# A change to a kernel

A Trainium2 kernel in raw Bass. Each change is traced through the code before it is run; then its result is given, and at the end why.

## The inputs

From the reference program:

~~~python
D_MODEL = 2048
BATCH = 1
SEQ = 256
DEPTH = 1
CHUNK = 64
N_META = 16
LEAD_PAD = CHUNK - N_META
Q_BLOCK = 128
MIX_WIDTH = D_MODEL
RET_WIDTH = MIX_WIDTH // 2
MLA_WIDTH = MIX_WIDTH - RET_WIDTH
RET_HEADS = 8
RET_HEAD_DIM = RET_WIDTH // RET_HEADS
MLA_HEADS = 8
MLA_V_DIM = MLA_WIDTH // MLA_HEADS
MLA_NOPE_DIM = 128
MLA_ROPE_DIM = 64
Q_LORA = 512
KV_LORA = 256
MLA_QK_DIM = MLA_NOPE_DIM + MLA_ROPE_DIM
D_FF = 4 * D_MODEL
ROPE_BASE = 10000.0
EPS = 1e-6
IN_SIZES = [RET_WIDTH, RET_WIDTH, RET_WIDTH, RET_WIDTH, Q_LORA, KV_LORA, MLA_ROPE_DIM]
IN_WIDTH = int(sum(IN_SIZES))
IN_SPLITS = [int(v) for v in np.cumsum(IN_SIZES)[:-1]]
kernel_name = "hymba_retention_mla_streaming_block"
_drawn_inputs = setup_inputs
def setup_inputs(seed: int = 0) -> dict:
    key = jax.random.key(seed)
    ks = jax.random.split(key, 16)
    f32 = jnp.float32
    def w(k, shape, fan_in):
        return jax.random.normal(k, shape, f32) * (fan_in ** -0.5)
    def gain(k, shape):
        return 1.0 + 0.02 * jax.random.normal(k, shape, f32)
    return {
        "x": jax.random.normal(ks[0], (BATCH, SEQ, D_MODEL), f32),
        "meta_tokens": jax.random.normal(ks[1], (N_META, D_MODEL), f32),
        "norm_mix_g": gain(ks[2], (DEPTH, D_MODEL)),
        "w_in": w(ks[3], (DEPTH, D_MODEL, IN_WIDTH), D_MODEL),
        "ret_out_g": gain(ks[4], (DEPTH, RET_WIDTH)),
        "q_norm_g": gain(ks[5], (DEPTH, Q_LORA)),
        "w_uq": w(ks[6], (DEPTH, Q_LORA, MLA_HEADS * MLA_QK_DIM), Q_LORA),
        "kv_norm_g": gain(ks[7], (DEPTH, KV_LORA)),
        "w_uk": w(ks[8], (DEPTH, KV_LORA, MLA_HEADS * MLA_NOPE_DIM), KV_LORA),
        "w_uv": w(ks[9], (DEPTH, KV_LORA, MLA_HEADS * MLA_V_DIM), KV_LORA),
        "mla_out_g": gain(ks[10], (DEPTH, MLA_WIDTH)),
        "w_o": w(ks[11], (DEPTH, MIX_WIDTH, D_MODEL), MIX_WIDTH),
        "norm_mlp_g": gain(ks[12], (DEPTH, D_MODEL)),
        "w_up": w(ks[13], (DEPTH, D_MODEL, D_FF), D_MODEL),
        "w_down": w(ks[14], (DEPTH, D_FF, D_MODEL), D_FF),
        "final_norm_g": gain(ks[15], (D_MODEL,)),
    }
def setup_inputs(seed=0):
    import zlib
    import numpy as np
    out = dict(_drawn_inputs(seed))
    spreads = {}
    factors = {'ret_out_g': 8.0,
     'q_norm_g': 4.841,
     'kv_norm_g': 3.386,
     'mla_out_g': 4.997,
     'norm_mlp_g': 3.66,
     'final_norm_g': 2.751}
    for name, (base, spread) in spreads.items():
        noise = np.random.default_rng([zlib.crc32(name.encode()), seed]).standard_normal(out[name].shape)
        drawn = base * np.exp(spread * noise) if base else spread * noise
        out[name] = __import__('jax').numpy.asarray(drawn.astype(out[name].dtype))
    for name, factor in factors.items():
        out[name] = (out[name] * factor).astype(out[name].dtype)
    return out
~~~

## The kernel

This version passes the check below. Parts that the changes do not touch are left out, as marked.

~~~python
from contextlib import ExitStack
import numpy as np
import concourse.bass as bass
from concourse import mybir
F32 = mybir.dt.float32
F32R = mybir.dt.float32r
ALU = mybir.AluOpType
ACT = mybir.ActivationFunctionType
AX = mybir.AxisListType
P = 128
D = 2048
FRAMES = 256
META = 16
TOK = META + FRAMES
CHUNK = 64
HEADS = 8
HD = 128
NOPE, ROPE = 128, 64
QL, KVL = 512, 256
DFF = 8192
EPS = 1e-6
KT = D // P
W = KT * P
RAWS = 4
C_KV, C_CQ, C_KR, C_HEAD0 = 0, 2, 6, 7
C_HEAD = C_HEAD0 + 3
C_GATE7 = C_HEAD + 4 * (HEADS - 1)
C_WO = C_GATE7 + 1
C_MLP = C_WO + KT
HALF_F = DFF // P // 2
# ... lines 31 to 41 stand in the diff
STORES = (0, 5, 10, 14, KT)
POOL_SCALED = (4, 9, 12, 13)
SIDE_Q, SIDE_R, SIDE_K, SIDE_V, SIDE_END = 0, 512, 1024, 1280, 1536
# ... lines 45 to 48 left out
G_END = 70
# ... lines 50 to 66 stand in the diff
    with ctx:
        sem = {n: ctx.enter_context(nc.semaphore(n)) for n in EVENTS}
# ... lines 69 to 73 left out
        def place(name, shape, dt=F32):
            t = nc.alloc_sbuf_tensor_at(name, [P] + shape, dt, offset=here[0])
            size = 4
            for n in shape:
                size *= n
            here[0] += (size + 31) // 32 * 32
            return t
# ... lines 81 to 83 left out
        xs = place("xs", [KT, 2 * TOK], F32R)
        hid_at = here[0]
# ... lines 86 to 92 stand in the diff
        sum_sq = place("sum_sq", [FRAMES])
        rstd = place("rstd", [FRAMES])
# ... lines 95 to 97 left out
        t2 = place("t2", [FRAMES])
# ... lines 99 to 101 left out
        cq = place("cq", [QL // P, FRAMES])
        cqs = place("cqs", [QL // P, 2 * FRAMES], F32R)
# ... lines 104 to 115 left out
        side_hi = place("side_hi", [SIDE_V], F32R)
        zk = place("zk", [TOK])
        swk = place("swk", [TOK])
        zq = place("zq", [FRAMES])
        swq = place("swq", [FRAMES])
        rq = place("rq", [FRAMES])
# ... lines 122 to 129 stand in the diff
        kn = place("kn", [TOK])
        pt_f = place("pt_f", [3, P])
        probs = place("probs", [SCORES])
        gate_z = place("gate_z", [FRAMES])
# ... lines 134 to 152 left out
        side_lo = place("side_lo", [SIDE_V], F32R)
        ret_s = place("ret_s", [640])
        q_rstd = place("q_rstd", [FRAMES])
        cen = place("cen", [FRAMES])
        gate = place("gate", [FRAMES])
# ... lines 158 to 161 left out
        acc = [bank(f"acc{i}") for i in range(2)]
        ps_qn, ps_qr, ps_kn, ps_v, ps_x, ps_y = (bank(n) for n in ("ps_qn", "ps_qr", "ps_kn", "ps_v", "ps_x", "ps_y"))
# ... lines 164 to 181 left out
        def _(sp):
            def load(src, c, more=0):
                if c >= RAWS:
                    sp.wait_ge(sem["lo_ready"], 2 * (c - RAWS) + 2 + 2 * more)
# ... lines 186 to 205 left out
            sp.wait_ge(sem["gate"], HEADS)
            sp.wait_ge(sem["gate_exp"], HEADS)
            sp.wait_ge(sem["ret_v"], 2 * HEADS)
            sp.dma_start(res[:], x_frames).then_inc(sem["x_back"], 16)
# ... lines 210 to 219 left out
            for a, b in zip(STORES, STORES[1:]):
                on_pool = sum(k < b for k in POOL_SCALED)
                sp.wait_ge(sem["fin_out"], b - on_pool)
                sp.wait_ge(sem["fin_pool"], on_pool)
                sp.dma_start(out[:, a:b, :], res[:, a:b, :]).then_inc(sem["stored"], 16)
            sp.wait_ge(sem["stored"], 16 * (len(STORES) - 1))
        @block.tensor
# ... lines 227 to 234 stand in the diff
                        pe.wait_ge(sem["lo_ready"], 2 * c + n // 8 + 1 + 2 * more)
                    if n == 0 and first and b >= 2:
                        pe.wait_ge(sem["acc_read"], b - 1 + bmore)
                    if ready is not None:
# ... lines 239 to 254 stand in the diff
                return lambda k: steps[k]() if k in steps else None
            def narrow(c, more=0, ready=None):
                a = acc[c % 2][:, 0:TOK]
                for k in range(KT):
                    if k % 8 == 0:
                        pe.wait_ge(sem["lo_ready"], 2 * c + k // 8 + 1 + 2 * more)
                    if k == 0 and c >= 2:
                        pe.wait_ge(sem["acc_read"], c - 1 + more)
                    if ready is not None:
                        ready(k)
                    wh = hi[c % 2][:, k * P:k * P + P]
                    wl = lo[c % 2][:, k * P:k * P + P]
# ... lines 267 to 270 left out
                        m.then_inc(sem["chunk_used"], 1)
            def mla_project(h, first=False):
# ... lines 273 to 277 left out
                pe.wait_ge(sem["side_lo"], h + 1)
                for (o, col, done) in ((ps_qn, SIDE_Q, sem["qn_ps"]), (ps_qr, SIDE_R, sem["qr_ps"])):
# ... lines 280 to 291 stand in the diff
                    wl = side_lo[:, SIDE_K + k * P:SIDE_K + (k + 1) * P]
                    mm(ps_kn[:, 0:TOK], wl, ckvs[:, k, 0:TOK], k == 0, False)
                    mm(ps_kn[:, 0:TOK], wh, ckvs[:, k, TOK:], False, False)
                    m = mm(ps_kn[:, 0:TOK], wh, ckvs[:, k, 0:TOK], False, k == KVL // P - 1)
                m.then_inc(sem["kn_ps"], 1)
# ... lines 297 to 300 left out
                m.then_inc(sem["v_ps"], 1)
            def mla_scores(h):
                pe.wait_ge(sem["qn_ready"], h + 1)
                pe.wait_ge(sem["kn_ready"], h + 1)
                pe.wait_ge(sem["qr_ready"], h + 1)
# ... lines 306 to 311 left out
                pe.wait_ge(sem["v_ready"], 2 * h + 2)
# ... lines 313 to 316 left out
            def mla_values(h):
                pe.wait_ge(sem["pt_f"], h + 1)
                pe.wait_ge(sem["pt_m"], h + 1)
                mm(ps_qn[:, 0:FRAMES], v_sb[:, 1, :], pt_f[:, 0:2, :].rearrange("p a t -> p (a t)"), True, False)
                mm(ps_qn[:, P:FRAMES], v_sb[:, 2, :], pt_f[:, 2, :], False, False)
                mm(ps_qn[:, 0:FRAMES], v_sb[:, 0, :], pt_m[:], False, True).then_inc(sem["mla_o_ps"], 1)
# ... lines 323 to 325 left out
                pe.wait_ge(sem["acc_read"], C_HEAD + 4 * g)
# ... lines 327 to 340 left out
            def ret_var(g):
                pe.wait_ge(sem["ret_sq"], g + 1)
                mm(ps_y[:, 0:FRAMES], ones, sq[:]).then_inc(sem["var_ps"], 1)
            def x_parts(k):
# ... lines 345 to 373 stand in the diff
                mla_turn(h)
# ... lines 375 to 379 left out
                head(i + 1, i)
# ... lines 381 to 394 stand in the diff
                    ret_var(HEADS - 1)
                if tile < HEADS:
# ... lines 397 to 403 stand in the diff
                for j in range(4):
                    wo_block(C_WO + j, 4 * i)
            for half in range(2):
                c0, b0 = C_MLP + half * C_HALF, C_MLP + half * B_HALF
# ... lines 408 to 414 stand in the diff
                    mm(ps_x[:, 0:FRAMES], ones, sum_sq[:]).then_inc(sem["h_ss_ps"], 1)
                for j in range(1, 4):
                    up(j)
                with pe.Fori(1, HALF_F // 4) as i:
                    for j in range(4):
                        up(j, 4 * i)
                cd, bd = c0 + HALF_F, b0 + HALF_F
                def down(n, more=0, bmore=0, guard=False):
# ... lines 423 to 429 stand in the diff
                down(1)
                with pe.Fori(1, KT // 2) as i:
                    down(0, 4 * i, 2 * i)
                    down(1, 4 * i, 2 * i)
            pe.wait_ge(sem["dn_ss"], 2 * KT - 1)
            mm(ps_x[:, 0:FRAMES], ones, sum_sq[:], True, False)
            pe.wait_ge(sem["dn_sq"], 2 * KT)
            mm(ps_x[:, 0:FRAMES], ones, sq[:], False, True).then_inc(sem["fin_ps"], 1)
        @block.scalar
        def _(act):
            def copy(o, i):
                return act.activation(o, i, ACT.Copy)
            def split_hi(c, part, more=0):
                if c < 0 or c >= C_END:
                    return
                if c == 0 and part == 0:
                    act.wait_ge(sem["first_half"], 16)
                elif part == 0 or c == 0:
                    act.wait_ge(raw_landed[c % RAWS], 16 * (c // RAWS + 1) + 4 * more)
# ... lines 449 to 465 stand in the diff
                act.wait_ge(sem["side_landed"], 16 * h + 16)
                copy(side_hi[:], side[:, 0:SIDE_V]).then_inc(sem["side_hi"], 1)
            act.wait_ge(sem["meta_pad"], 2)
# ... lines 469 to 473 left out
                act.activation(xs[:, k, 0:TOK], x_in[:, k, :], ACT.Identity, scale=gain(G_MIX + k)).then_inc(sem["x_hi"], 1)
# ... lines 475 to 481 left out
            for c in range(2):
                split_hi(c + 2, 0)
                split_hi(c + 2, 1)
# ... lines 485 to 491 stand in the diff
                               scale=gain(G_Q + k)).then_inc(sem["cq_hi"], 1)
# ... lines 493 to 505 left out
            act.wait_ge(sem["chunk_used"], 2 * C_KR + 2)
            copy(zk[:], acc[C_KR % 2][:, 0:TOK]).then_inc(sem["acc_read"], 1)
            split_hi(8, 1)
# ... lines 509 to 516 stand in the diff
            def k_block(h, c, more):
                split_hi(c + 2, 0, more)
                act.wait_ge(sem["chunk_used"], 2 * c + 2 + 2 * more)
# ... lines 520 to 522 left out
                copy(swk[64:128, :], a[0:64, 0:TOK]).then_inc(sem["acc_read"], 1)
                split_hi(c + 2, 1, more)
            def v_block(h, c, more):
# ... lines 526 to 535 stand in the diff
            def mla_exp(h):
                for n, (c0, keys) in enumerate(((0, Q0K), (Q0K, Q1K))):
# ... lines 538 to 556 left out
                act.activation(z[:], ps_y[:, 0:FRAMES], ACT.Sqrt, bias=eps, scale=1.0 / HD).then_inc(sem["ret_sd"], 1)
# ... lines 558 to 567 stand in the diff
            act.wait_ge(sem["v_ps"], 1)
            side_load(1)
            v_block(0, C_HEAD0 + 2, 0)
            mla_turned(0)
            mla_square(0)
# ... lines 573 to 583 stand in the diff
                    ret_decay(h)
                if not last:
                    act.wait_ge(sem["v_ps"], h + 1)
# ... lines 587 to 596 left out
            with act.Fori(1, HEADS - 2) as i:
# ... lines 598 to 604 stand in the diff
# ... lines 605 to 608 left out
                act.activation(hid[:, HEADS + k, 0:FRAMES], mla_o[:, k, :], ACT.Identity,
                               scale=gain(G_MLA + k)).then_inc(sem["mla_hi"], 1)
            split_hi(C_GATE7 + 2, 0)
# ... lines 612 to 628 stand in the diff
                               scale=gain(G_MLP + j)).then_inc(sem["m_hi"], 1)
            with act.Fori(0, KT // 4) as i:
# ... lines 631 to 643 stand in the diff
                    act.wait_ge(sem["dn_ss"], KT)
                for j in range(4):
                    up(j, j, root=half == 0 and j == 0)
# ... lines 647 to 659 stand in the diff
                    act.activation(sq[:], res[:, n, :], ACT.Square).then_inc(sem["dn_sq"], 1)
                    if half == 1:
                        act.activation(res[:, n, :], res[:, n, :], ACT.Identity,
                                       scale=gain(G_FIN + n)).then_inc(sem["fin_g"], 1)
# ... lines 664 to 668 left out
            act.wait_ge(sem["fin_ps"], 1)
            act.activation(z[:], ps_x[:, 0:FRAMES], ACT.Sqrt, bias=eps, scale=1.0 / D).then_inc(sem["fin_sd"], 1)
        @block.vector
        def _(dve):
            def tt(o, a, b, op):
                return dve.tensor_tensor(o, a, b, op)
            def split_lo(c, part, more=0):
                if c >= C_END:
                    return
# ... lines 678 to 686 stand in the diff
                                         in1=xs[:, k, 0:TOK].bitcast(F32), op0=ALU.mult,
                                         op1=ALU.subtract).then_inc(sem["x_lo"], 1)
# ... lines 689 to 702 left out
                dve.wait_ge(sem["chunk_used"], 2 * c + 2)
                dve.tensor_copy(ckv[:, c, :], acc[c % 2][:, 0:TOK]).then_inc(sem["acc_read"], 1)
            dve.wait_ge(sem["kv_sq"], 1)
            tt(kv_sq[:, 0, :], kv_sq[:, 0, :], kv_sq[:, 1, :], ALU.add).then_inc(sem["kv_sum"], 1)
            def side_rest(h):
                dve.wait_ge(sem["side_hi"], h + 1)
# ... lines 709 to 715 stand in the diff
# ... lines 716 to 726 left out
            dve.reciprocal(rstdx[:], rx_sd[:]).then_inc(sem["rstdx"], 1)
            dve.wait_ge(sem["rstdx"], 1)
# ... lines 729 to 748 left out
            dve.wait_ge(sem["acc_read"], C_KR + 1)
# ... lines 750 to 762 left out
            tt(q_rstd[:], cq_var[:], rstdx[:, META:], ALU.mult).then_inc(sem["stat"], 1)
# ... lines 764 to 772 stand in the diff
                tt(swq[:], swq[:], sin_r[:, META:], ALU.mult).then_inc(sem["rq_sin"], 1)
# ... lines 774 to 778 left out
                dve.wait_ge(sem["acc_read"], c + 1 + m)
# ... lines 780 to 784 left out
            def v_norm(h, c, m):
                split_lo(c + 2, 0, m)
                dve.wait_ge(sem["chunk_used"], 2 * c + 2 + 2 * m)
# ... lines 788 to 801 stand in the diff
                tt(qr[0:ROPE, :], qr[0:ROPE, :], qr_v[0:ROPE, :], ALU.add).then_inc(sem["qr_ready"], 1)
# ... lines 803 to 836 left out
            def ret_norm(g):
# ... lines 838 to 842 left out
                dve.wait_ge(sem["gate"], g + 1)
                dve.scalar_tensor_tensor(out=cen[:], in0=r[:], scalar=gain(G_RET + g), in1=gate[:], op0=ALU.mult,
                                         op1=ALU.mult).then_inc(sem["ret_a"], 1)
# ... lines 846 to 861 stand in the diff
# ... lines 862 to 866 left out
# ... lines 867 to 877 stand in the diff
# ... lines 878 to 900 left out
            for k in range(POOL_TILE):
# ... lines 902 to 908 stand in the diff
            dve.wait_ge(sem["gate_exp"], HEADS)
            dve.wait_ge(sem["ret_sd"], HEADS)
            dve.scalar_tensor_tensor(out=gate[:], in0=gate[:], scalar=1.0, in1=z[:], op0=ALU.add,
                                     op1=ALU.mult).then_inc(sem["gate_den"], 1)
            dve.wait_ge(sem["gate_den"], HEADS)
# ... lines 914 to 916 left out
            dve.wait_ge(sem["gate"], HEADS)
# ... lines 918 to 921 left out
# ... lines 922 to 953 stand in the diff
                for j in range(4):
                    up(j, j, root=half == 0 and j == 0)
# ... lines 956 to 958 left out
                cd, bd = c0 + HALF_F, b0 + HALF_F
                def down(n, j0, m=0, ahead=True):
                    c = cd + 2 * j0
                    if ahead:
# ... lines 963 to 974 stand in the diff
                    for j in range(2):
                        down(2 * i + j, j, 4 * i)
                down(KT - 2, 0, 4 * (KT // 2 - 1), True)
                down(KT - 1, 1, 4 * (KT // 2 - 1), half == 0)
            dve.wait_ge(sem["fin_sd"], 1)
            dve.reciprocal(rstd[:], z[:]).then_inc(sem["fin_rstd"], 1)
            dve.wait_ge(sem["fin_rstd"], 1)
            dve.wait_ge(sem["fin_g"], KT)
            for k in range(KT):
                if k not in POOL_SCALED:
                    tt(res[:, k, :], res[:, k, :], rstd[:], ALU.mult).then_inc(sem["fin_out"], 1)
        @block.gpsimd
        def _(pool):
            def tt(o, a, b, op):
                return pool.tensor_tensor(o, a, b, op)
            pool.memset(v_sb[:, 0, :], 0.0).then_inc(sem["meta_pad"], 1)
            pool.memset(pt_m[:], 0.0).then_inc(sem["meta_pad"], 1)
            pool.memset(ret_s[:, FRAMES + P:], 0.0).then_inc(sem["meta_pad"], 1)
            pool.memset(sum_sq[:], 0.0).then_inc(sem["meta_pad"], 1)
# ... lines 994 to 1004 left out
                pool.wait_ge(sem["acc_read"], c + 1 + m)
                tt(rq[:], zq[:], cos_r[:, META:], ALU.mult).then_inc(sem["rq_cos"], 1)
            def k_cos(h, c, m):
                pool.wait_ge(sem["acc_read"], c + 1 + m)
                tt(rk[:], zk[:], cos_r, ALU.mult).then_inc(sem["rk_cos"], 1)
            def qr_cos(h):
                pool.wait_ge(sem["qr_raw"], h + 1)
                tt(qr[0:ROPE, :], qr_z[0:ROPE, :], cos_q, ALU.mult).then_inc(sem["qr_u"], 1)
# ... lines 1013 to 1021 stand in the diff
            pool.wait_ge(sem["cq_lo"], QL // P)
            pool.memset(ret_v[:, 0, :], 0.0).then_inc(sem["meta_pad"], 1)
# ... lines 1024 to 1027 left out
            k_cos(0, C_HEAD0 + 1, 0)
            pool.wait_ge(sem["meta_pad"], 5)
# ... lines 1030 to 1036 stand in the diff
                k_cos(h, c + 2, m)
                mla_sum(h)
            g = HEADS - 1
# ... lines 1040 to 1076 stand in the diff
                tt(res[:, k, :], res[:, k, :], rstd[:], ALU.mult).then_inc(sem["fin_pool"], 1)
# ... lines 1078 to 1117 left out
def kernel(x, meta_tokens, norm_mix_g, w_in, ret_out_g, q_norm_g, w_uq, kv_norm_g, w_uk, w_uv, mla_out_g, w_o,
# ... lines 1119 to 1126 left out
    order = [blocks(wckv), blocks(wcq), blocks(np.concatenate([wkr, swapped(wkr)], 1)), bq[0:1], bk[0:1], bv[0:1]]
# ... lines 1128 to 1139 left out
    half = DFF // 2
    down = a(w_down)[0].reshape(2, DOWN_PER_BLOCK, D, D)
    down = np.stack([np.stack([blocks(down[i, j]) for j in range(DOWN_PER_BLOCK)], 1) for i in range(2)])
    down = down.reshape(-1, P, W)
    frames = rows(a(x)[0].T)
# ... lines 1145 to 1158 left out
~~~

## The check

Each version is built for the chip and then run in the instruction-level simulator with its race detector on. The run must end, and the outputs must be finite and agree with the reference within bounds. A version can fail by a data race, a semaphore race, a deadlock, NaN or inf, wrong values, a read of memory that it has not written, or a refusal by the build. The simulator fills memory that was never written with NaN and refuses most reads of bytes that still belong to an earlier tile. The race detector takes semaphore waits and drains, with what follows from them, as order. Queue order serves between TensorE's matmuls and transposes, except in the row-tile case below; on another engine it does not order a compute instruction's write after an earlier compute instruction's read, whatever the distance. It also counts as data races, when nothing orders them, two engines on one PSUM bank and 32-partition quadrant, reads included; two matmuls from different row tiles of one tiling mode into one bank and quadrant; and two Pool instructions in which different Q7 cores both read or both write the same 16 partitions, the cores being counted from each operand's start partition. A wait on an engine's compute instruction covers its earlier compute instructions. Most reads of SBUF or PSUM bytes last written under another tensor's name are refused, padding included.

## Change 1, to the kernel above

~~~diff
--- before.py
+++ after.py
@@ -31,11 +31,6 @@
 DOWN_PER_BLOCK = HALF_F // KT
 C_HALF = HALF_F + DOWN_PER_BLOCK * KT
 B_HALF = HALF_F + KT
-W_HEAD0 = 4
-W_HEAD = 5
-W_GATE7 = W_HEAD + 2 * (HEADS - 1)
-W_WO = W_GATE7 + 1
-W_MLP = W_WO + KT
 C_END = C_MLP + 2 * C_HALF
 WO_ORDER = [*range(HEADS - 1), *range(HEADS, 2 * HEADS), HEADS - 1]
 POOL_TILE = 4
@@ -50,17 +45,17 @@
 F0, F1 = META, META + P
 Q0K, Q1K = META + P, TOK
 SCORES = Q0K + Q1K
-EVENTS = """hi_ready lo_ready chunk_used acc_read half_b
+EVENTS = """hi_ready lo_ready chunk_used acc_read
 x_hi x_lo meta_pad ssx ss_x_ps ss_q_ps ss_k_ps rx_sd rstdx cq_raw cq_sq cq_sum cq_sd cq_scaled cq_hi cq_lo cq_var kv_var
 kv_raw kv_sq kv_sum kv_sd kv_scaled kv_hi kv_lo kr_raw kr_ready tables stat
-side_hi side_lo qn_ps qr_ps kn_ps v_ps qn_b qr_b qn_raw qn_ready qr_raw qr_ready qr_u kn_ready v_ready
+side_hi side_lo qn_ps qr_ps kn_ps v_ps qn_ready qr_raw qr_ready qr_u kn_ready v_ready
 mla_s_ps mla_s mla_max mla_exp mla_inv mla_p pt_ps pt_m pt_f mla_o_ps mla_o mla_sq mla_ss mla_ss_ps mla_sd
 mla_rstd mla_a mla_a_pool mla_hi mla_lo
 rq_raw rq_sw rq_cos rq_sin rq_ready rk_raw rk_cos rk_sin rk_ready decay ret_s_ps ret_y_ps ret_s ret_v
 ret_o_ps ret_o cen_ps cen ret_sq var_ps ret_sd ret_inv ret_y ret_a ret_hi ret_lo
-gate_raw gate_z gate_exp gate_den gate_inv gate
-x_back wo_res h_ready m_hi m_lo h_sq h_ss h_ss_ps h_sd h_rstd
-up_z up_r up_sq up_hi up_lo dn_res dn_h dn_sq dn_ss fin_ps fin_sd fin_rstd fin_out fin_g fin_pool last_a stored
+gate_raw gate_exp gate_den gate_inv gate
+x_back h_ready m_hi m_lo h_sq h_ss h_ss_ps h_sd h_rstd
+ up_sq up_hi up_lo dn_h dn_sq dn_ss fin_ps fin_sd fin_rstd fin_out fin_g fin_pool stored
 side_landed first_half gains_landed consts_landed table_in""".split()
 def hymba_block(nc, w_in, w_side, w_o, w_up, w_down, x_all, x_frames, gains_in, consts_in, out):
     ctx = ExitStack()
@@ -86,7 +81,6 @@
         hid = place("hid", [HALF_F, 2 * FRAMES], F32R)
         res_at = here[0]
         res = place("res", [KT, FRAMES])
-        half_b = [place(f"half_b{i}", [FRAMES]) for i in range(2)]
         gains = place("gains", [G_END])
         consts = place("consts", [K_END])
         rstdx = place("rstdx", [TOK])
@@ -122,8 +116,6 @@
         assert here[0] <= hid_at + 2 * KT * TOK * 4
         here[0] = res_at
         qn = place("qn", [FRAMES])
-        qn_b = place("qn_b", [FRAMES])
-        qr_b = place("qr_b", [FRAMES])
         qr_z = place("qr_z", [FRAMES])
         qr_v = place("qr_v", [FRAMES])
         qr = place("qr", [FRAMES])
@@ -227,8 +219,8 @@
         def _(pe):
             def mm(o, l, m, start=True, stop=True):
                 return pe.matmul(o, l, m, start=start, stop=stop)
-            def wide(c, b, wide_of, hi_of, more=0, bmore=0, first=True, last=True, order=None, ready=None):
-                a = acc[b % 2]
+            def frames(c, b, lo_of, hi_of, more=0, bmore=0, first=True, last=True, order=None, ready=None):
+                a = acc[b % 2][:, 0:FRAMES]
                 order = order or list(range(KT))
                 for n, k in enumerate(order):
                     if n % 8 == 0:
@@ -239,16 +231,13 @@
                         ready(k)
                     wh = hi[c % 2][:, k * P:k * P + P]
                     wl = lo[c % 2][:, k * P:k * P + P]
-                    end = last and n == KT - 1
-                    if end:
-                        mm(a[:, FRAMES:], wl, hi_of(k), False, False)
-                    m = mm(a[:].rearrange("p (a t) -> p a t", a=2), wh, wide_of(k), first and n == 0, end)
-                    if not end:
-                        m = mm(a[:, FRAMES:], wl, hi_of(k), False, False)
+                    mm(a, wl, hi_of(k), first and n == 0, False)
+                    mm(a, wh, lo_of(k), False, False)
+                    m = mm(a, wh, hi_of(k), False, last and n == KT - 1)
                     if n % 8 == 7:
                         m.then_inc(sem["chunk_used"], 1)
-            def x_wide(k):
-                return xs[:, k, :].rearrange("p (a t) -> p a t", a=2)[:, :, META:]
+            def x_rest(k):
+                return xs[:, k, TOK + META:]
             def x_hi(k):
                 return xs[:, k, META:TOK]
             def inside(steps):
@@ -280,12 +269,9 @@
                     for k in range(QL // P):
                         wh = side_hi[:, col + k * P:col + (k + 1) * P]
                         wl = side_lo[:, col + k * P:col + (k + 1) * P]
-                        end = k == QL // P - 1
-                        if end:
-                            mm(o[:, FRAMES:], wl, cqs[:, k, 0:FRAMES], False, False)
-                        m = mm(o[:], wh, cqs[:, k, :], k == 0, end)
-                        if not end:
-                            mm(o[:, FRAMES:], wl, cqs[:, k, 0:FRAMES], False, False)
+                        mm(o[:, 0:FRAMES], wl, cqs[:, k, 0:FRAMES], k == 0, False)
+                        mm(o[:, 0:FRAMES], wh, cqs[:, k, FRAMES:], False, False)
+                        m = mm(o[:, 0:FRAMES], wh, cqs[:, k, 0:FRAMES], False, k == QL // P - 1)
                     m.then_inc(done, 1)
                 for k in range(KVL // P):
                     wh = side_hi[:, SIDE_K + k * P:SIDE_K + (k + 1) * P]
@@ -345,29 +331,29 @@
                 pe.wait_ge(sem["x_lo"], k + 1)
             narrow(0, ready=x_parts)
             narrow(1)
-            wide(2, 2, x_wide, x_hi)
-            wide(3, 3, x_wide, x_hi)
+            frames(2, 2, x_rest, x_hi)
+            frames(3, 3, x_rest, x_hi)
             pe.wait_ge(sem["consts_landed"], 16)
             pe.wait_ge(sem["ssx"], 5)
             mm(ps_x[:, 0:TOK], ones, x_sq[:, 0, :]).then_inc(sem["ss_x_ps"], 1)
             pe.wait_ge(sem["kv_sum"], 1)
             mm(ps_v[:, 0:TOK], ones, kv_sq[:, 0, :]).then_inc(sem["ss_k_ps"], 1)
-            wide(4, 4, x_wide, x_hi)
-            wide(5, 5, x_wide, x_hi)
+            frames(4, 4, x_rest, x_hi)
+            frames(5, 5, x_rest, x_hi)
             narrow(6)
             pe.wait_ge(sem["cq_sum"], QL // P)
             mm(ps_y[:, 0:FRAMES], ones, cq_ss[:]).then_inc(sem["ss_q_ps"], 1)
-            wide(C_HEAD0, C_HEAD0, x_wide, x_hi)
+            frames(C_HEAD0, C_HEAD0, x_rest, x_hi)
             narrow(C_HEAD0 + 1, ready=inside({5: lambda: mla_project(0, True)}))
             narrow(C_HEAD0 + 2, ready=inside({4: lambda: mla_scores(0)}))
             mla_turn(0)
             def head(h, i, first=False):
                 c = C_HEAD
                 m = 4 * i
-                wide(c, c, x_wide, x_hi, m, m, ready=inside({6: lambda: mla_values(0)}) if first else None)
+                frames(c, c, x_rest, x_hi, m, m, ready=inside({6: lambda: mla_values(0)}) if first else None)
                 mla_project(h)
                 ret_scores(h - 1, first)
-                wide(c + 1, c + 1, x_wide, x_hi, m, m)
+                frames(c + 1, c + 1, x_rest, x_hi, m, m)
                 mla_scores(h)
                 ret_values(h - 1)
                 narrow(c + 2, m)
@@ -381,14 +367,14 @@
             def mla_total():
                 pe.wait_ge(sem["mla_ss"], HEADS)
                 mm(ps_kn[:, 0:FRAMES], ones, sum_sq[:]).then_inc(sem["mla_ss_ps"], 1)
-            wide(C_GATE7, C_GATE7, x_wide, x_hi, ready=inside({
+            frames(C_GATE7, C_GATE7, x_rest, x_hi, ready=inside({
                 3: lambda: ret_scores(HEADS - 1), 7: mla_total, 13: lambda: ret_values(HEADS - 1)}))
-            def hid_wide(k):
-                return hid[:, k, :].rearrange("p (a t) -> p a t", a=2)
+            def hid_rest(k):
+                return hid[:, k, FRAMES:]
             def hid_hi(k):
                 return hid[:, k, 0:FRAMES]
             def wo_block(c, more=0):
-                wide(c, c, lambda k: hid_wide(WO_ORDER[k]), lambda k: hid_hi(WO_ORDER[k]), more, more)
+                frames(c, c, lambda k: hid_rest(WO_ORDER[k]), lambda k: hid_hi(WO_ORDER[k]), more, more)
             def mixed(k):
                 tile = WO_ORDER[k]
                 if tile == 2:
@@ -397,7 +383,7 @@
                     pe.wait_ge(sem["ret_lo"], tile + 1)
                 else:
                     pe.wait_ge(sem["mla_lo"], tile - HEADS + 1)
-            wide(C_WO, C_WO, lambda k: hid_wide(WO_ORDER[k]), lambda k: hid_hi(WO_ORDER[k]), ready=mixed)
+            frames(C_WO, C_WO, lambda k: hid_rest(WO_ORDER[k]), lambda k: hid_hi(WO_ORDER[k]), ready=mixed)
             for j in range(1, 4):
                 wo_block(C_WO + j)
             with pe.Fori(1, KT // 4) as i:
@@ -408,7 +394,7 @@
                 def m_parts(k):
                     pe.wait_ge(sem["m_lo"], k + 1)
                 def up(j, more=0, ready=None):
-                    wide(c0 + j, b0 + j, x_wide, x_hi, more, more, ready=ready)
+                    frames(c0 + j, b0 + j, x_rest, x_hi, more, more, ready=ready)
                 up(0, ready=m_parts if half == 0 else None)
                 if half == 0:
                     pe.wait_ge(sem["h_ss"], KT)
@@ -423,7 +409,7 @@
                     for part in range(DOWN_PER_BLOCK):
                         def up_parts(k, part=part):
                             pe.wait_ge(sem["up_lo"], half * HALF_F + part * KT + k + 1)
-                        wide(cd + DOWN_PER_BLOCK * n + part, bd + n, lambda k: hid_wide(part * KT + k),
+                        frames(cd + DOWN_PER_BLOCK * n + part, bd + n, lambda k: hid_rest(part * KT + k),
                              lambda k: hid_hi(part * KT + k), more, bmore, first=part == 0,
                              last=part == DOWN_PER_BLOCK - 1, ready=up_parts if guard else None)
                 down(0, guard=True)
@@ -449,17 +435,9 @@
                 if c >= 2:
                     act.wait_ge(sem["chunk_used"], 2 * (c - 2) + part + 1 + 2 * more)
                 copy(halves(hi, c, part), raw_half(c, part)).then_inc(sem["hi_ready"], 1)
-            def b_copy(c, w, more=0):
-                act.wait_ge(sem["chunk_used"], 2 * c + 2 + 2 * more)
-                return copy(half_b[w % 2][:], acc_of[0][:, FRAMES:]).then_inc(sem["half_b"], 1)
-            acc_of = [None]
-            def wide_block(c, b, w, more=0, ahead=True):
-                acc_of[0] = acc[b % 2]
-                if ahead:
-                    split_hi(c + 2, 0, more)
-                b_copy(c, w, more)
-                if ahead:
-                    split_hi(c + 2, 1, more)
+            def split_both(c, more=0):
+                split_hi(c, 0, more)
+                split_hi(c, 1, more)
             def side_load(h):
                 act.dma_start(side[:], w_side[h]).then_inc(sem["side_landed"], 16)
             def side_split(h):
@@ -485,7 +463,7 @@
             act.wait_ge(sem["acc_read"], C_CQ)
             act.activation(kv_sq[:], ckv[:], ACT.Square).then_inc(sem["kv_sq"], 1)
             def cq_block(k):
-                wide_block(C_CQ + k, C_CQ + k, k)
+                split_both(C_CQ + k + 2)
                 act.wait_ge(sem["acc_read"], C_CQ + k + 1)
                 act.activation(cq_sq[:, k, :], cq[:, k, :], ACT.Square).then_inc(sem["cq_sq"], 1)
                 act.activation(cqs[:, k, 0:FRAMES], cq[:, k, :], ACT.Identity,
@@ -509,8 +487,8 @@
             act.wait_ge(sem["cq_var"], 1)
             act.activation(cq_sd[:], cq_var[:], ACT.Sqrt, bias=eps, scale=1.0 / QL).then_inc(sem["cq_sd"], 1)
             side_split(0)
-            def q_block(h, c, w, more):
-                wide_block(c, c, w, more)
+            def q_block(h, c, more):
+                split_both(c + 2, more)
                 act.wait_ge(sem["acc_read"], c + 1 + more)
                 copy(swq[0:64, :], zq[64:128, :]).then_inc(sem["rq_sw"], 1)
                 copy(swq[64:128, :], zq[0:64, :]).then_inc(sem["rq_sw"], 1)
@@ -526,10 +504,6 @@
                 split_hi(c + 2, 0, more)
                 split_hi(c + 2, 1, more)
             def mla_in(h):
-                act.wait_ge(sem["qn_ps"], h + 1)
-                copy(qn_b[:], ps_qn[:, FRAMES:]).then_inc(sem["qn_b"], 1)
-                act.wait_ge(sem["qr_ps"], h + 1)
-                copy(qr_b[:], ps_qr[:, FRAMES:]).then_inc(sem["qr_b"], 1)
                 act.wait_ge(sem["v_ps"], h + 1)
                 copy(v_sb[0:META, 0, :], ps_v[0:META, 0:P]).then_inc(sem["v_ready"], 1)
                 copy(v_sb[:, 1:3, :].rearrange("p a t -> p (a t)"), ps_v[:, P:3 * P]).then_inc(sem["v_ready"], 1)
@@ -558,10 +532,10 @@
             def ret_round(g):
                 act.wait_ge(sem["ret_a"], g + 1)
                 copy(hid[:, g, 0:FRAMES], cen[:]).then_inc(sem["ret_hi"], 1)
-            def gate_exp(g):
-                act.wait_ge(sem["gate_z"], g + 1)
+            def gate_exp(g, c, more):
+                act.wait_ge(sem["acc_read"], c + 1 + more)
                 act.activation(gate[:], gate_z[:], ACT.Exp, scale=-1.0).then_inc(sem["gate_exp"], 1)
-            q_block(0, C_HEAD0, W_HEAD0, 0)
+            q_block(0, C_HEAD0, 0)
             mla_in(0)
             k_block(0, C_HEAD0 + 1, 0)
             mla_exp(0)
@@ -573,11 +547,11 @@
             side_split(1)
             def head(h, i, first=False, last=False):
                 c, m = C_HEAD, 4 * i
-                wide_block(c, c, W_HEAD, m)
+                split_both(c + 2, m)
                 ret_decay(h - 1, first)
                 mla_in(h)
-                gate_exp(h - 1)
-                q_block(h, c + 1, W_HEAD + 1, m)
+                gate_exp(h - 1, c, m)
+                q_block(h, c + 1, m)
                 ret_out(h - 1)
                 mla_exp(h)
                 if last:
@@ -598,7 +572,6 @@
                 head(i + 1, i)
             head(HEADS - 1, HEADS - 2, last=True)
             g = HEADS - 1
-            acc_of[0] = acc[C_GATE7 % 2]
             act.wait_ge(sem["mla_ss_ps"], 1)
             act.activation(rstd[:], ps_kn[:, 0:FRAMES], ACT.Sqrt, bias=eps, scale=1.0 / (HEADS * HD)).then_inc(sem["mla_sd"], 1)
             def mla_round(k):
@@ -612,17 +585,16 @@
             mla_round(0)
             mla_round(1)
             ret_out(g)
-            b_copy(C_GATE7, W_GATE7)
             mla_round(2)
             mla_round(3)
             ret_root(g)
-            gate_exp(g)
+            gate_exp(g, C_GATE7, 0)
             for k in range(4, HEADS):
                 mla_round(k)
             split_hi(C_GATE7 + 2, 1)
             ret_round(g)
             def wo_block(j, j0, more=0):
-                wide_block(C_WO + j0, C_WO + j0, W_WO + j0, more)
+                split_both(C_WO + j0 + 2, more)
                 act.wait_ge(sem["acc_read"], C_WO + j0 + 1 + more)
                 act.activation(sq[:], res[:, j, :], ACT.Square).then_inc(sem["h_sq"], 1)
                 act.activation(xs[:, j, META:TOK], res[:, j, :], ACT.Identity,
@@ -631,13 +603,13 @@
                 for j in range(4):
                     wo_block(4 * i + j, j, 4 * i)
             for half in range(2):
-                c0, b0, w0 = C_MLP + half * C_HALF, C_MLP + half * B_HALF, W_MLP + half * B_HALF
+                c0, b0 = C_MLP + half * C_HALF, C_MLP + half * B_HALF
                 def up(n, j0, more=0, root=False):
-                    wide_block(c0 + j0, b0 + j0, w0 + j0, more)
+                    split_both(c0 + j0 + 2, more)
                     if root:
                         act.wait_ge(sem["h_ss_ps"], 1)
                         act.activation(rstd[:], ps_x[:, 0:FRAMES], ACT.Sqrt, bias=eps, scale=1.0 / D).then_inc(sem["h_sd"], 1)
-                    act.wait_ge(sem["up_r"], n + 1 + half * HALF_F)
+                    act.wait_ge(sem["acc_read"], b0 + j0 + 1 + more)
                     act.activation(sq[:], r[:], ACT.Square).then_inc(sem["up_sq"], 1)
                     act.activation(hid[:, n, 0:FRAMES], r[:], ACT.Square).then_inc(sem["up_hi"], 1)
                 if half == 1:
@@ -647,13 +619,12 @@
                 with act.Fori(1, HALF_F // 4) as i:
                     for j in range(4):
                         up(4 * i + j, j, 4 * i)
-                cd, bd, wd = c0 + HALF_F, b0 + HALF_F, w0 + HALF_F
+                cd, bd = c0 + HALF_F, b0 + HALF_F
                 def down(n, j0, more=0, ahead=True):
                     c = cd + 2 * j0
                     if ahead:
-                        split_hi(c + 2, 0, more)
-                        split_hi(c + 2, 1, more)
-                    wide_block(c + 1, bd + j0, wd + j0, more, ahead)
+                        split_both(c + 2, more)
+                        split_both(c + 3, more)
                     act.wait_ge(sem["acc_read"], bd + n + 1)
                     if half == 1 and not ahead:
                         act.wait_ge(sem["dn_ss"], 2 * KT - 1)
@@ -678,9 +649,9 @@
                 dve.wait_ge(sem["hi_ready"], 2 * c + part + 1 + 2 * more)
                 tt(halves(lo, c, part), raw_half(c, part), halves(hi, c, part).bitcast(F32),
                    ALU.subtract).then_inc(sem["lo_ready"], 1)
-            def sum_ab(o, b, w, wmore=0):
-                dve.wait_ge(sem["half_b"], w + 1 + wmore)
-                return tt(o, acc[b % 2][:, 0:FRAMES], half_b[w % 2][:], ALU.add)
+            def block_done(c, b, more=0):
+                dve.wait_ge(sem["chunk_used"], 2 * c + 2 + 2 * more)
+                return acc[b % 2][:, 0:FRAMES]
             def x_rest(k):
                 dve.wait_ge(sem["x_hi"], k + 1)
                 dve.scalar_tensor_tensor(out=xs[:, k, TOK:], in0=x_in[:, k, :], scalar=gain(G_MIX + k),
@@ -709,7 +680,7 @@
                 tt(side_lo[:], side[:, 0:SIDE_V], side_hi[:].bitcast(F32), ALU.subtract).then_inc(sem["side_lo"], 1)
             def cq_block(k):
                 split_lo(C_CQ + k + 2, 0)
-                sum_ab(cq[:, k, :], C_CQ + k, k).then_inc(sem["acc_read"], 1)
+                dve.tensor_copy(cq[:, k, :], block_done(C_CQ + k, C_CQ + k)).then_inc(sem["acc_read"], 1)
                 split_lo(C_CQ + k + 2, 1)
                 dve.wait_ge(sem["cq_sq"], k + 1)
                 if k == 0:
@@ -764,9 +735,9 @@
             dve.wait_ge(sem["stat"], 5)
             tt(cos_q, cos_q, q_rstd[0:ROPE, :], ALU.mult).then_inc(sem["tables"], 1)
             tt(sin_q, sin_q, q_rstd[ROPE:, :], ALU.mult).then_inc(sem["tables"], 1)
-            def q_sum(h, c, w, m, wm):
+            def q_out(h, c, m):
                 split_lo(c + 2, 0, m)
-                sum_ab(zq[:], c, w, wm).then_inc(sem["acc_read"], 1)
+                dve.tensor_copy(zq[:], block_done(c, c, m)).then_inc(sem["acc_read"], 1)
                 split_lo(c + 2, 1, m)
             def q_rope(h):
                 dve.wait_ge(sem["rq_sw"], 2 * h + 2)
@@ -788,14 +759,12 @@
                 tt(rv[:], acc[c % 2][:, 0:TOK], rstdx[:], ALU.mult).then_inc(sem["acc_read"], 1)
                 split_lo(c + 2, 1, m)
             def mla_in(h):
-                dve.wait_ge(sem["qn_b"], h + 1)
-                tt(qn[:], ps_qn[:, 0:FRAMES], qn_b[:], ALU.add).then_inc(sem["qn_raw"], 1)
-                dve.wait_ge(sem["qr_b"], h + 1)
-                tt(qr_z[:], ps_qr[:, 0:FRAMES], qr_b[:], ALU.add).then_inc(sem["qr_raw"], 1)
+                dve.wait_ge(sem["qn_ps"], h + 1)
+                tt(qn[:], ps_qn[:, 0:FRAMES], q_rstd[:], ALU.mult).then_inc(sem["qn_ready"], 1)
+                dve.wait_ge(sem["qr_ps"], h + 1)
+                dve.tensor_copy(qr_z[:], ps_qr[:, 0:FRAMES]).then_inc(sem["qr_raw"], 1)
                 dve.wait_ge(sem["kn_ps"], h + 1)
                 dve.tensor_copy(kn[:], ps_kn[:, 0:TOK]).then_inc(sem["kn_ready"], 1)
-                dve.wait_ge(sem["qn_raw"], h + 1)
-                tt(qn[:], qn[:], q_rstd[:], ALU.mult).then_inc(sem["qn_ready"], 1)
                 dve.wait_ge(sem["qr_raw"], h + 1)
                 tt(qr_v[0:ROPE, :], qr_z[ROPE:, :], sin_q, ALU.mult).then_inc(sem["qr_u"], 1)
                 dve.wait_ge(sem["qr_u"], 2 * h + 2)
@@ -846,16 +815,16 @@
             def ret_rest(g):
                 dve.wait_ge(sem["ret_hi"], g + 1)
                 tt(hid[:, g, FRAMES:], cen[:], hid[:, g, 0:FRAMES].bitcast(F32), ALU.subtract).then_inc(sem["ret_lo"], 1)
-            def gate_sum(g, c, w, m, wm):
+            def gate_norm(g, c, m):
                 split_lo(c + 2, 0, m)
-                sum_ab(gate_z[:], c, w, wm).then_inc(sem["acc_read"], 1)
+                tt(gate_z[:], block_done(c, c, m), rstdx[:, META:], ALU.mult).then_inc(sem["acc_read"], 1)
                 split_lo(c + 2, 1, m)
             def gate_inv(g):
                 dve.wait_ge(sem["gate_exp"], g + 1)
                 dve.tensor_scalar(gate[:], gate[:], 1.0, None, ALU.add).then_inc(sem["gate_den"], 1)
                 dve.wait_ge(sem["gate_den"], g + 1)
                 dve.reciprocal(gate[:], gate[:]).then_inc(sem["gate_inv"], 1)
-            q_sum(0, C_HEAD0, W_HEAD0, 0, 0)
+            q_out(0, C_HEAD0, 0)
             mla_in(0)
             q_rope(0)
             k_rope(0, C_HEAD0 + 1, 0)
@@ -867,11 +836,11 @@
             side_rest(1)
             def head(h, i, last=False):
                 c, m = C_HEAD, 4 * i
-                gate_sum(h - 1, c, W_HEAD, m, 2 * i)
+                gate_norm(h - 1, c, m)
                 mla_in(h)
                 ret_in(h - 1)
                 gate_inv(h - 1)
-                q_sum(h, c + 1, W_HEAD + 1, m, 2 * i)
+                q_out(h, c + 1, m)
                 mla_softmax(h)
                 q_rope(h)
                 mla_norm(h)
@@ -902,7 +871,7 @@
                 mla_scale(k)
             mla_rest(0)
             mla_rest(1)
-            sum_ab(gate_z[:], C_GATE7, W_GATE7).then_inc(sem["acc_read"], 1)
+            tt(gate_z[:], block_done(C_GATE7, C_GATE7), rstdx[:, META:], ALU.mult).then_inc(sem["acc_read"], 1)
             split_lo(C_GATE7 + 2, 0)
             mla_rest(2)
             mla_rest(3)
@@ -922,32 +891,30 @@
             mla_rest(7)
             ret_rest(g)
             split_lo(C_GATE7 + 2, 1)
-            def residual(n, b, res_ready):
-                dve.wait_ge(res_ready[0], res_ready[1])
-                tt(res[:, n, :], acc[b % 2][:, 0:FRAMES], t2[:], ALU.add).then_inc(sem["acc_read"], 1)
+            def residual(n, c, b, more):
+                tt(res[:, n, :], block_done(c, b, more), res[:, n, :], ALU.add).then_inc(sem["acc_read"], 1)
             def wo_block(j, j0, m=0):
                 split_lo(C_WO + j0 + 2, 0, m)
-                residual(j, C_WO + j0, (sem["wo_res"], j + 1))
+                residual(j, C_WO + j0, C_WO + j0, m)
                 split_lo(C_WO + j0 + 2, 1, m)
                 dve.wait_ge(sem["m_hi"], j + 1)
                 dve.scalar_tensor_tensor(out=xs[:, j, TOK + META:], in0=res[:, j, :], scalar=gain(G_MLP + j),
                                          in1=xs[:, j, META:TOK].bitcast(F32), op0=ALU.mult,
                                          op1=ALU.subtract).then_inc(sem["m_lo"], 1)
+            dve.wait_ge(sem["x_back"], 16)
             with dve.Fori(0, KT // 4) as i:
                 for j in range(4):
                     wo_block(4 * i + j, j, 4 * i)
             for half in range(2):
-                c0, b0, w0 = C_MLP + half * C_HALF, C_MLP + half * B_HALF, W_MLP + half * B_HALF
+                c0, b0 = C_MLP + half * C_HALF, C_MLP + half * B_HALF
                 def up(n, j0, m=0, root=False):
                     split_lo(c0 + j0 + 2, 0, m)
-                    sum_ab(z[:], b0 + j0, w0 + j0, m).then_inc(sem["acc_read"], 1)
                     if root:
                         dve.wait_ge(sem["h_sd"], 1)
                         dve.reciprocal(rstd[:], rstd[:]).then_inc(sem["h_rstd"], 1)
                         dve.wait_ge(sem["h_rstd"], 1)
-                    dve.wait_ge(sem["acc_read"], b0 + j0 + 1 + m)
-                    dve.scalar_tensor_tensor(out=r[:], in0=z[:], scalar=0.0, in1=rstd[:], op0=ALU.max,
-                                             op1=ALU.mult).then_inc(sem["up_r"], 1)
+                    dve.scalar_tensor_tensor(out=r[:], in0=block_done(c0 + j0, b0 + j0, m), scalar=0.0, in1=rstd[:],
+                                             op0=ALU.max, op1=ALU.mult).then_inc(sem["acc_read"], 1)
                     split_lo(c0 + j0 + 2, 1, m)
                     dve.wait_ge(sem["up_hi"], n + 1 + half * HALF_F)
                     tt(hid[:, n, FRAMES:], sq[:], hid[:, n, 0:FRAMES].bitcast(F32), ALU.subtract).then_inc(sem["up_lo"], 1)
@@ -963,12 +930,7 @@
                         split_lo(c + 2, 0, m)
                         split_lo(c + 2, 1, m)
                         split_lo(c + 3, 0, m)
-                    if half == 1 and not ahead:
-                        sum_ab(t2[:], bd + j0, W_MLP + 2 * B_HALF - 1).then_inc(sem["last_a"], 1)
-                        dve.wait_ge(sem["last_a"], 1)
-                        tt(res[:, n, :], t2[:], res[:, n, :], ALU.add).then_inc(sem["acc_read"], 1)
-                    else:
-                        residual(n, bd + j0, (sem["dn_res"], n + 1 + half * KT))
+                    residual(n, c + 1, bd + j0, m)
                     if ahead:
                         split_lo(c + 3, 1, m)
                 with dve.Fori(0, KT // 2 - 1) as i:
@@ -1013,9 +975,6 @@
             def mla_sum(h):
                 pool.wait_ge(sem["mla_sq"], h + 1)
                 tt(sum_sq[:], sum_sq[:], t2[:], ALU.add).then_inc(sem["mla_ss"], 1)
-            def gate_norm(g, c, m):
-                pool.wait_ge(sem["acc_read"], c + 1 + m)
-                tt(gate_z[:], gate_z[:], rstdx[:, META:], ALU.mult).then_inc(sem["gate_z"], 1)
             def gate_mul(g):
                 pool.wait_ge(sem["gate_inv"], g + 1)
                 tt(gate[:], gate_z[:], gate[:], ALU.mult).then_inc(sem["gate"], 1)
@@ -1030,7 +989,6 @@
             mla_sum(0)
             with pool.Fori(0, HEADS - 1) as i:
                 c, m, h = C_HEAD, 4 * i, i + 1
-                gate_norm(h - 1, c, m)
                 qr_cos(h)
                 gate_mul(h - 1)
                 q_cos(h, c + 1, m)
@@ -1040,37 +998,29 @@
             pool.wait_ge(sem["mla_rstd"], 1)
             for k in range(POOL_TILE, HEADS):
                 tt(mla_o[:, k, :], mla_o[:, k, :], rstd[:], ALU.mult).then_inc(sem["mla_a_pool"], 1)
-            gate_norm(g, C_GATE7, 0)
-            pool.wait_ge(sem["gate_z"], HEADS)
+            pool.wait_ge(sem["acc_read"], C_GATE7 + 1)
             pool.wait_ge(sem["cen"], HEADS)
             tt(cen[:], cen[:], gate_z[:], ALU.mult).then_inc(sem["gate"], 1)
-            def res_sum(n, w, wm, done):
-                pool.wait_ge(sem["half_b"], w + 1 + wm)
-                tt(t2[:], half_b[w % 2][:], res[:, n, :], ALU.add).then_inc(done, 1)
             pool.wait_ge(sem["mla_ss_ps"], 1)
             pool.memset(sum_sq[:], 0.0).then_inc(sem["meta_pad"], 1)
             pool.wait_ge(sem["meta_pad"], 6)
-            pool.wait_ge(sem["x_back"], 16)
             with pool.Fori(0, KT // 4) as i:
                 for j in range(4):
-                    res_sum(4 * i + j, W_WO + j, 4 * i, sem["wo_res"])
                     pool.wait_ge(sem["h_sq"], 4 * i + j + 1)
                     tt(sum_sq[:], sum_sq[:], sq[:], ALU.add).then_inc(sem["h_ss"], 1)
             for half in range(2):
-                w0 = W_MLP + half * B_HALF + HALF_F
                 pool.wait_ge(sem["h_ss_ps"] if half == 0 else sem["dn_ss"], 1 if half == 0 else KT)
                 pool.memset(sum_sq[:], 0.0).then_inc(sem["meta_pad"], 1)
                 pool.wait_ge(sem["meta_pad"], 7 + half)
-                def down(n, w, wm, last=False):
+                def down(n, last=False):
                     if not last:
-                        res_sum(n, w, wm, sem["dn_res"])
                         pool.wait_ge(sem["dn_sq"], n + 1 + half * KT)
                         tt(sum_sq[:], sum_sq[:], sq[:], ALU.add).then_inc(sem["dn_ss"], 1)
                 with pool.Fori(0, KT // 2 - 1) as i:
                     for j in range(2):
-                        down(2 * i + j, w0 + j, 2 * i)
-                down(KT - 2, w0 + KT - 2, 0)
-                down(KT - 1, w0 + KT - 1, 0, half == 1)
+                        down(2 * i + j)
+                down(KT - 2)
+                down(KT - 1, half == 1)
             pool.wait_ge(sem["fin_rstd"], 1)
             pool.wait_ge(sem["fin_g"], KT)
             for k in POOL_SCALED:
~~~

### Trace

1. Hunks in order.
 - W_* constants go. EVENTS loses half_b, qn_b, qr_b, qn_raw, gate_z, wo_res, up_z, up_r, dn_res, last_a.
 - SBUF: half_b, qn_b, qr_b go.
 - PE: `wide` becomes `frames`, three 256-column matmuls into `acc[b % 2][:, 0:FRAMES]`. mla_project does likewise in ps_qn and ps_qr.
 - ACT: b_copy and wide_block go, and split_both comes. The mla_in copies of `ps_qn` and `ps_qr` go. gate_exp waits on acc_read. wo_block, up and down lose the B copy.
 - DVE: sum_ab becomes block_done, a wait on chunk_used. Gate scaling moves here from Pool. residual adds into res in place. up reads PSUM directly.
 - Pool: gate_norm and res_sum go, with wo_res and dn_res.

2. Arithmetic of `frames`. For each k: wl·hi, wh·lo, wh·hi. `mm(a, wl, hi_of(k), first and n == 0, False)` starts the group, and the rest accumulate on the same 256 columns. That is the same sum as the old A plus B halves. `x_rest` returns `xs[:, k, TOK + META:]`, 256 columns, the lo part of the frames; `hid_rest` is `hid[:, k, FRAMES:]`, also 256. A down group starts only with part 0, n 0. One group per bank is open. The values agree.

3. Is the chunk index of each block_done right? Its wait is `2 * c + 2 + 2 * more`. For q_out in head, c = C_HEAD+1 and more = 4i, four chunks per trip: right. For down n=2i+j, DVE passes c+1 = cd+2j+1 with m=4i, the block's second chunk. The tail down(14, 0, 28) gives cd+29 = cd+2·14+1, and down(15, 1, 28) gives cd+31. All match the PE's `cd + DOWN_PER_BLOCK * n + part`. Python evaluates block_done as an argument, so the wait is emitted before the instruction that reads PSUM.

4. Reuse of acc. PE waits `acc_read` at b-1+bmore before block b, so b-2 has been drained. Each 256-column block now has one reader, DVE, which increments acc_read itself. ACT increments it only in k_block, and its q_block first waits `c + 1 + more`. The increments stay in order there.

5. Could split_both deadlock? ACT's split_hi(c+2, 1) waits chunk_used 2c+2, which the PE gives from chunk c alone. DVE's split_lo(c+2, 0) needs only the first half. In the root up, DVE now waits h_sd before draining block b0. h_sd comes from ACT after h_ss_ps, and PE issues that right after up(0) and h_ss ≥ KT, needing neither the drain of b0 nor chunk c0+2. No cycle.

6. Gate path. At head h, DVE writes gate_z for h-1. The earlier readers are ACT gate_exp(h-2), awaited by gate_inv(h-2), and Pool gate_mul(h-2), awaited by `dve.wait_ge(sem["gate"], g + 1)` in ret_norm. ACT then overwrites gate after acc_read. That DVE increment follows ret_norm(h-2), assuming the partly unseen head calls it as the passing loop needs. Pool gate_mul reads gate_z after gate_inv, a later DVE instruction. For g=7 Pool waits `acc_read` C_GATE7+1 explicitly. Closed on the printed lines.

7. mla_in. DVE reads ps_qn with q_rstd in SBUF, one PSUM tensor, which is legal. qn_ready still follows that read, and mla_scores waits on it before mla_values writes ps_qn. Pool's mla_sum(h-1) precedes qr_cos(h), and qr_cos feeds qr_u, then qr_ready, so the loss of gate_norm does not unhook t2.

8. In up, r and sq. DVE writes r with acc_read b0+j0+1; ACT squares it twice, `up_hi` on the second. DVE waits up_hi before reading sq and before the next r. ACT's next sq write waits for the next acc_read, which lies after DVE's read of sq. Closed.

9. Now the removed waits wo_res. What did they order besides t2? Shared buffer sq in the w_o phase: ACT writes `act.activation(sq[:], res[:, j, :], ACT.Square).then_inc(sem["h_sq"], 1)`. Pool reads it in `tt(sum_sq[:], sum_sq[:], sq[:], ALU.add).then_inc(sem["h_ss"], 1)`. Before the change, ACT's write for j+1 waited acc_read. DVE's residual(j+1) behind that waited `wo_res` j+2, and Pool issued that res_sum after its add for j. So Pool's read of sq(j) was ordered before ACT's write of sq(j+1).

10. The same chain after the change, by hand. j=0: ACT waits acc_read C_WO+1, writes sq, h_sq=1. Pool waits h_sq 1 and starts reading sq.
 - ACT goes on to j=1: split_both(C_WO+3) waits raw_landed, then chunk_used of block C_WO+1. Then it waits acc_read C_WO+2 and writes sq.
 - acc_read C_WO+2 comes from `residual(j, C_WO + j0, C_WO + j0, m)`, which waits only chunk_used. DVE before it waits m_hi 1 and hi_ready.
 - PE waits lo_ready and acc_read, and first looks at h_ss in `pe.wait_ge(sem["h_ss"], KT)` after up(0).
 - The loads wait on lo_ready.
 No link contains h_ss. Pool's read for j=0 and ACT's write for j=1 are unordered, and so are the middle pair j=7/8 and the last 14/15.

11. Does some other Pool increment reach ACT or DVE there? Pool's loop now holds only the h_sq wait and the add. The meta_pad memset comes before the loop. No. Distance in time, a whole block of 48 matmuls, is not order for the detector.

12. The down loop repeats it. ACT writes sq with dn_sq after `act.wait_ge(sem["acc_read"], bd + n + 1)`, and Pool adds sq after dn_sq. dn_res is gone, so residual waits only chunk_used. Only the very last tile keeps `act.wait_ge(sem["dn_ss"], 2 * KT - 1)`. Likewise ACT's first up writes sq, but its root waits h_ss_ps, which covers all of h_ss.

13. In-place res. `dve.wait_ge(sem["x_back"], 16)` stands before the w_o loop, so the load is ordered. Space only shrinks.

14. Weighing: the arithmetic, indices, gate path and PSUM use hold. The removed wo_res and dn_res also carried the release of sq from Pool to ACT. Without them a write after a read on two engines has no order. The first meeting is w_o block 1, on every schedule as far as ordering goes. Values would likely still be right by timing, so the forecast is a data race report on sq.

Verdict before the run: it fails with a data race (chance of passing: 4 in 100).

### Result

The version failed with a data race.

~~~text
RaceCondition: Single-core race (core 0)
WRITE(sq_65) without proper synchronization with prior op READ(sq_65) which is Pool instruction #61, but this WRITE is only synchronized with Pool instructions through #59.
Prior Instruction I-6285 :  PL TensorTensor wait:S[h_sq]>=R[Pool_tmp_6282] out=[dt.float32@sum_sq_63_set:[[256, 128], [1, 256]]] in=[dt.float32@sum_sq_63_set:[[256, 128], [1, 256]], dt.float32@sq_65_set:[[256, 128], [1, 256]]] op=AluOpType.add  update:S[h_ss]++1
Current Instruction I-4503 : ACT Activation out=[dt.float32@sq_65_set:[[256, 128], [1, 256]]] in=[dt.float32@res_59_set:R[Activation_tmp_4501][[4096, 128], [1, 256]], 0, 1, 0] func=ActivationFunctionType.Square  update:S[h_sq]++1
~~~

## Trying a fix

Step 10 found this: ACT's `h_sq` write of `sq` (I-4503) is covered only through Pool #59, while Pool #61 (I-6285), the `h_ss` add, still reads. Step 12 names the same slip in down. ACT must wait for `h_ss` and `dn_ss` before each overwrite.

~~~diff
--- before.py
+++ after.py
@@ -597,4 +597,5 @@
                 split_both(C_WO + j0 + 2, more)
                 act.wait_ge(sem["acc_read"], C_WO + j0 + 1 + more)
+                act.wait_ge(sem["h_ss"], j)
                 act.activation(sq[:], res[:, j, :], ACT.Square).then_inc(sem["h_sq"], 1)
                 act.activation(xs[:, j, META:TOK], res[:, j, :], ACT.Identity,
@@ -627,6 +628,5 @@
                         split_both(c + 3, more)
                     act.wait_ge(sem["acc_read"], bd + n + 1)
-                    if half == 1 and not ahead:
-                        act.wait_ge(sem["dn_ss"], 2 * KT - 1)
+                    act.wait_ge(sem["dn_ss"], n + half * KT)
                     act.activation(sq[:], res[:, n, :], ACT.Square).then_inc(sem["dn_sq"], 1)
                     if half == 1:
~~~

Before tile j, ACT waits for j Pool adds, or `n + half * KT` in down; at the last tile that is the old `2 * KT - 1`. Pool's next add then also follows its previous `sum_sq` write through ACT. Each add needs only the preceding square, so no cycle arises, and the first wait is for 0. No space is added. The remaining risk is a second race behind the first, likely in left-out lines. Chance of passing: 87 in 100.

The patched version passed the check.

The run confirms the waits on `h_ss` and `dn_ss`; it was not run on a chip. The patch cures the fault. It gives up ACT writing `sq` ahead of Pool's previous add. The down hunk was not tested alone. "Each add needs only the preceding square" is too narrow: the first add also stands behind Pool's memset, by `pool.wait_ge(sem["meta_pad"], 6)`.

## Why change 1 failed

Before the change, DVE's residual for j+1 waited `wo_res` j+2, which Pool raised after its add for j; that protected `sq` as a side effect.

The Trainium skill's architecture overview gives the rule: engines run independently, and unsynchronised access to one memory is a real hazard. A chip is exposed too. A whole block between the writes probably hides it there, but nothing guarantees that (not run).

The trace in hindsight. Steps 9 to 11 decided it: they found the order that `wo_res` had carried and followed the ACT chain without meeting `h_ss`.

Step 4 is false in "ACT increments it only in k_block": ACT also does so in `copy(zk[:], acc[C_KR % 2][:, 0:TOK]).then_inc(sem["acc_read"], 1)`. The conclusion is unaffected.

Step 12's second race, in the down loop, was shown by no message; the patched version has it ordered by the `dn_ss` wait on every tile. Step 6 rested on a partly unseen `head`, and step 10's remark on the loads on mostly left-out lines. The later pass supports the gate path and the arithmetic in the simulator.

To carry over. When a change removes a producer step and its semaphore, list every shared buffer whose earlier read or write by that engine was ordered through it, here the reads of `sq` and the writes of `sum_sq` behind `wo_res` and `dn_res`, and find a wait that still puts that access before the next conflicting one.
